# A change to a kernel

A Trainium2 kernel in raw Bass. Each change is traced through the code before it is run; then its result is given, and at the end why.

## The inputs

From the reference program:

~~~python
D_MODEL = 1024
BATCH = 1
SEQ = 512
DEPTH = 1
GLA_HEADS = 4
GLA_KEY_DIM = D_MODEL // 2
GLA_VALUE_DIM = D_MODEL
GLA_HEAD_K = GLA_KEY_DIM // GLA_HEADS
GLA_HEAD_V = GLA_VALUE_DIM // GLA_HEADS
GATE_RANK = 16
GATE_NORMALIZER = 16.0
CHUNK = 64
POOL_GROUPS = 4
POOL_WIDTH = D_MODEL // 2
POOL_GROUP_W = POOL_WIDTH // POOL_GROUPS
POOL_OUT_GROUP_W = D_MODEL // POOL_GROUPS
POOL_WINDOWS = (2, 4, 8, 16)
N_BRANCHES = 2
D_FF = -(-8 * D_MODEL // (3 * 256)) * 256
IN_WIDTH = 2 * GLA_KEY_DIM + 2 * GLA_VALUE_DIM + 2 * GATE_RANK + POOL_WIDTH + N_BRANCHES * D_MODEL
EPS = 1e-6
ATTN_HEADS = 8
ATTN_HEAD_DIM = 64
ATTN_WIDTH = ATTN_HEADS * ATTN_HEAD_DIM
DILATED_PATTERNS = ((128, 1), (512, 4), (2048, 16))
ATTN_BLOCK = 128
N_BUCKETS = 32
MAX_DISTANCE = 2048
NEG_INF = -1e30
HGRN_HEADS = 8
HGRN_KEY_DIM = 128
HGRN_VAL_DIM = 128
HGRN_FDIM = HGRN_HEADS * HGRN_KEY_DIM
HGRN_WIDTH = HGRN_HEADS * HGRN_VAL_DIM
HGRN_CHUNK = 64
_drawn_inputs = setup_inputs
def setup_inputs(seed=0):
    out = dict(first_inputs(seed))
    for name, value in second_inputs(seed + 1).items():
        if name != "x":
            out[name + "_2"] = value
    return out
def setup_inputs(seed=0):
    import zlib
    import numpy as np
    out = dict(_drawn_inputs(seed))
    spreads = {}
    factors = {'b_decay_fwd': 5.754,
     'b_decay_bwd': 5.541,
     'gla_norm': 3.584,
     'b_ada_2': 3.353,
     'norm_g_2': 2.896,
     'hgrn_onorm_g_2': 4.064,
     'hgrn_lb_2': 5.58}
    for name, (base, spread) in spreads.items():
        noise = np.random.default_rng([zlib.crc32(name.encode()), seed]).standard_normal(out[name].shape)
        drawn = base * np.exp(spread * noise) if base else spread * noise
        out[name] = __import__('jax').numpy.asarray(drawn.astype(out[name].dtype))
    for name, factor in factors.items():
        out[name] = (out[name] * factor).astype(out[name].dtype)
    return out
~~~

## The kernel

This version passes the check below. Parts that the changes do not touch are left out, as marked.

~~~python
import concourse.bass as bass
from concourse import mybir
from contextlib import ExitStack
import numpy as np
P = 128
DM = 1024
L = 512
KT = DM // P
TT = L // P
GLA_HEADS, DK, DV, CHUNK = 4, 128, 256, 64
NCH = L // CHUNK
RANK = 16
POOL_WINDOWS = (2, 4, 8, 16)
NG = len(POOL_WINDOWS)
PAD = 8
# ... lines 16 to 21 stand in the diff
PATTERNS = ((128, 1), (512, 4), (2048, 16))
NEG_INF = -1e30
EPS = 1e-6
LEVELS = 7
BW = 640
# ... lines 27 to 36 left out
U_LR, U_HEAD, U_C, U_POOL, U_BR, U_OUT = 0, 1, 17, 23, 24, 28
U_FIN, U_FOUT, U_ATT, U_HG, U_G2 = 32, 54, 70, 78, 94
U_BA, U_BB, U_OUT2, U_END = 102, 104, 108, 112
def first_tile(u):
# ... lines 41 to 46 left out
    if u <= U_ATT:
# ... lines 48 to 53 left out
def shape_constants():
    f = np.float32
    ident = np.eye(P, dtype=f)
# ... lines 57 to 82 left out
def build(nc, inp, out):
# ... lines 84 to 88 left out
    def at(name, kb, shape, dt=f32):
        return nc.alloc_sbuf_tensor_at(name, shape, dt, offset=BASE + int(kb * KB))
    raw = at("raw", 0, [P, 2, 16 * P])
    whi = at("whi", 16, [P, 2, 16 * P], f32r)
    wlo = at("wlo", 32, [P, 2, 16 * P], f32r)
    hhi = at("hhi", 48, [P, KT, L], f32r)
    hlo = at("hlo", 64, [P, KT, L], f32r)
# ... lines 96 to 98 left out
    ident = at("ident", S0, [P, P])
# ... lines 100 to 111 left out
    amax = at("amax", S0 + 3.75, [P, 2, TT])
    xss, xrs = amax[:, 0, :], amax[:, 1, :]
    aden = at("aden", S0 + 4, [P, 2, TT])
    dec = at("dec", S0 + 4.25, [P, 2, NCH])
    relb = at("relb", S0 + 4.375, [P, A_HEADS])
    tick = at("tick", S0 + 3.4375, [1, 8])
    A0 = 101.5
# ... lines 119 to 159 left out
    oa = at("oa", A0, [P, AW // P, L])
    ob = at("ob", A0 + 8, [P, KT, L])
    sga = at("sga", A0 + 24, [P, KT, L])
    sgb = at("sgb", A0 + 40, [P, KT, L])
    aq, ak = at("aq", A0 + 56, [P, L]), at("ak", A0 + 58, [P, L])
    av, az = at("av", A0 + 60, [P, L]), at("az", A0 + 62, [P, L])
# ... lines 166 to 172 stand in the diff
    hw = at("hw", A0 + 68, [P, LEVELS, L])
    hqe, hkd = at("hqe", A0 + 82, [P, L]), at("hkd", A0 + 84, [P, L])
    hkT = at("hkT", A0 + 86, [P, TT, P])
    hit = at("hit", A0 + 88, [P, TT, P])
    hsc = at("hsc", A0 + 90, [P, TT, P])
# ... lines 178 to 186 left out
    bias_dram = nc.dram_tensor("bias_scratch", (A_HEADS, BW), f32, kind="Internal").ap()
    ctx = ExitStack()
    with ctx:
        acc = [ctx.enter_context(nc.psum_tensor(f"acc{b}", [P, L], f32)) for b in range(4)]
        M = [ctx.enter_context(nc.psum_tensor(f"mid{b}", [P, L], f32)) for b in range(4)]
        def sem(name):
            return ctx.enter_context(nc.semaphore(name))
        s_acc_free = [sem(f"acc_free{b}") for b in range(4)]
        s_unit_in = [sem(f"unit_in{b}") for b in range(2)]
        s_ada_in = [sem(f"ada_in{b}") for b in range(2)]
        s_a_out = sem("a_out")
        s_a_tr = sem("a_tr")
        s_acc_full = sem("acc_full")
# ... lines 200 to 217 left out
        s_aexp = sem("aexp")
        s_amax = sem("amax")
        s_aprob = sem("aprob")
        s_apt = sem("apt")
        s_apv = sem("apv")
        s_arec = sem("arec")
        s_av_tr = sem("av_tr")
        s_avt = sem("avt")
# ... lines 226 to 284 left out
        s_logit = sem("logit")
# ... lines 286 to 320 left out
        s_score = sem("score")
        s_silu_c = sem("silu_c")
        s_unit_hi = sem("unit_hi")
        s_unit_lo = sem("unit_lo")
# ... lines 325 to 339 left out
        s_y_tr = sem("y_tr")
        def later(n):
            return not isinstance(n, int) or n > 0
        def nth(n):
# ... lines 344 to 349 stand in the diff
            return t[:, ds(k, 1)] if not isinstance(k, int) else t[:, k:k + 1]
        def vtile(v):
            return v.rearrange("p (a b) -> p a b", b=P)
        def used_before(u, lin=None):
# ... lines 354 to 356 left out
        def split_hi(act, u, slot, n=16 * P, lin=None):
            act.wait_ge(s_unit_in[slot], unit_count(u, slot))
            if later(used_before(u, lin)):
                act.wait_ge(s_acc_full, used_before(u, lin))
            nc.scalar.activation(whi[:, slot, 0:n], raw[:, slot, 0:n], ACT.Copy).then_inc(s_unit_hi, 1)
        def split_lo(pool, u, slot, n=16 * P):
            pool.wait_ge(s_unit_hi, u + 1)
            nc.gpsimd.tensor_tensor(wlo[:, slot, 0:n], raw[:, slot, 0:n], whi[:, slot, 0:n].bitcast(f32),
                                    ALU.subtract).then_inc(s_unit_lo, 1)
        def unit_count(u, slot):
            return 32 * (u // 2 + 1) if isinstance(u, int) else (u - slot) * 16 + 32
        def raw_free(sp, u):
            if later(u - 1):
                sp.wait_ge(s_unit_lo, u - 1)
        def pe_tile(bank, slot, j, nk, ncol, xh, xl):
            for k in range(nk):
                h = whi[:, slot, k * ncol + j * P:k * ncol + (j + 1) * P]
                lo = wlo[:, slot, k * ncol + j * P:k * ncol + (j + 1) * P]
                nc.tensor.matmul(acc[bank][:, :], h, xh[:, k, :], start=(k == 0), stop=False)
# ... lines 376 to 381 stand in the diff
                for k in range(KT):
                    h, lo = whi[:, slot, k * DV:(k + 1) * DV], wlo[:, slot, k * DV:(k + 1) * DV]
                    xs = slice(t * P, (t + 1) * P)
                    nc.tensor.matmul(o, xh[:, k, xs], h, start=(k == 0), stop=False)
                    nc.tensor.matmul(o, xh[:, k, xs], lo, start=False, stop=False)
                    last = nc.tensor.matmul(o, xl[:, k, xs], h, start=False, stop=(k == KT - 1))
            last.then_inc(s_acc_full, 1)
        def kview(w, c0, n):
            return w.rearrange("(k p) n -> p k n", p=P)[:, :, ds(c0, n)]
        def rawk(slot, nk, ncol, j0=0, n=None):
            return raw[:, slot, 0:nk * ncol].rearrange("p (k n) -> p k n", k=nk)[:, :, j0:j0 + (n or ncol)]
        def TL(u0, c, per=0, i=0):
            t = first_tile(u0) + c
            if isinstance(i, int):
                t += per * i
                return t % 4, t + 1, t // 4
            return t % 4, t + 1 + i * per, t // 4 + i * (per // 4)
        def moved(u0, c, per=0, i=0):
            b, _, free = TL(u0, c, per, i)
            return s_acc_free[b], free + 1
        w_in, w_in2 = inp["w_in"][0], inp["w_in_2"][0]
        w_fin, w_fout = inp["w_ffn_in"][0], inp["w_ffn_out"][0]
        def bias_load(eng, i):
            eng.dma_start(abias[:, :, :], bass.AP(tensor=bias_dram.tensor, offset=i * (2 * BW),
                                                  ap=[[1, P], [BW, 2], [1, L]])).then_inc(s_bias_in, 32)
# ... lines 407 to 417 left out
        def _(sp):
            def load(u, slot, src, nk=KT, ncol=2 * P):
                raw_free(sp, u)
                sp.dma_start(rawk(slot, nk, ncol), src).then_inc(s_unit_in[slot], 32)
            def load_pair(u, slot, w, ca, cb):
                raw_free(sp, u)
                sp.dma_start(rawk(slot, KT, 2 * P, 0, P), kview(w, ca, P)).then_inc(s_unit_in[slot], 16)
                sp.dma_start(rawk(slot, KT, 2 * P, P, P), kview(w, cb, P)).then_inc(s_unit_in[slot], 16)
            xn = inp["x"][0].rearrange("(t p) d -> t p d", p=P)
            sp.dma_start(ident[:, :], inp["ident"]).then_inc(s_id_in, 16)
# ... lines 428 to 509 left out
        def _(act):
            A = nc.scalar.activation
            LN_EXP = "natural_log_exp_and_others"
# ... lines 513 to 535 left out
            for t in range(TT):
# ... lines 537 to 539 left out
                A(nsq[:, :, :].rearrange("p a n -> p (a n)"), xnat[:, t, :], ACT.Square,
                  accum_out=xss[:, t:t + 1]).then_inc(s_x_rms, 1)
# ... lines 542 to 555 left out
            b, full, _ = TL(U_LR, 0)
# ... lines 557 to 583 left out
            def head_evict_qk(h):
                for c, dst, sc in ((0, gq, DK ** -0.5), (1, gk, 1.0)):
                    b, full, _ = TL(U_HEAD, c, 8, h)
# ... lines 587 to 590 left out
            def head_evict_ga(h):
                for c in range(2):
                    b, full, _ = TL(U_HEAD, 2 + c, 8, h)
                    act.wait_ge(s_acc_full, full)
                    A(cols(sig_ga, h * 2 + c), acc[b][:, :], ACT.Sigmoid).then_inc(s_acc_free[b], 1)
            def head_evict_v(h):
                for c in range(2):
                    b, full, _ = TL(U_HEAD, 4 + c, 8, h)
# ... lines 599 to 602 left out
            def head_evict_r(h):
                for c in range(2):
                    b, full, _ = TL(U_HEAD, 6 + c, 8, h)
# ... lines 606 to 660 left out
            for j in range(2):
                split_hi(act, U_C + j + 1, (U_C + j + 1) % 2)
                for c in range(2):
                    b, full, _ = TL(U_C, 2 * j + c)
# ... lines 665 to 669 left out
            for j in range(4):
# ... lines 671 to 680 left out
                for c in range(2):
                    b, full, _ = TL(U_C, 4 + 2 * j + c)
# ... lines 683 to 690 left out
            for j in range(4):
                split_hi(act, U_BR + j + 1, (U_BR + j + 1) % 2)
                for c in range(2):
                    k = 2 * j + c
                    act.wait_ge(s_merged, k + 1)
                    A(mhi[:, k, :], sig_ga[:, k, :], ACT.Copy).then_inc(s_merge_hi, 1)
            act.wait_ge(s_merge_lo, KT)
            for j in range(4):
                for k in (2 * j, 2 * j + 1):
                    act.wait_ge(s_x_tr, k + 1)
                    A(xres[:, k, :], M[k % 4][:, :], ACT.Copy).then_inc(s_x_res, 1)
                split_hi(act, U_OUT + j + 1, (U_OUT + j + 1) % 2)
                for k in (2 * j, 2 * j + 1):
                    act.wait_ge(*moved(U_OUT, k))
# ... lines 705 to 708 left out
            def ffn_tile(i, j):
                b, full, _ = TL(U_FIN, 2 * j, 4, i)
                act.wait_ge(s_acc_full, full)
                A(fsg[:, j, :], acc[b][:, :], ACT.Sigmoid).then_inc(s_f_sig, 1)
                bu, _, free = TL(U_FIN, 2 * j + 1, 4, i)
                act.wait_ge(s_acc_free[bu], free + 1)
                A(cols(ahi, i * 2 + j), faa[:, j, :], ACT.Copy).then_inc(s_f_hi, 1)
# ... lines 716 to 724 left out
            with act.Fori(0, 4) as i:
                for j in range(4):
                    v = U_FOUT + 1 + j
                    split_hi(act, v + i * 4, v % 2, FT // 2 * P if j < 3 else 16 * P, lin=first_tile(v - 1) + i * 4)
                    if j % 2:
                        k = i * 2 + j // 2
                        act.wait_ge(*moved(U_FOUT, j, 4, i))
                        act.wait_ge(s_norm_acc, k + nth(1))
                        A(fsg[:, 0, :], cols(xres, k), ACT.Square).then_inc(s_norm_sq, 1)
                        act.wait_ge(s_mid_acc, k + 1)
                        A(fsg[:, 1, :], cols(xres, k), ACT.Square, scale=col(vcol, k + R_NFIN)).then_inc(s_mid_sq, 1)
            def att_split(i, j):
                v = U_ATT + 1 + j
                split_hi(act, v + i * 2, v % 2, lin=first_tile(v - 1) + i * 4)
            nc.scalar.preload_act_table_set(LN_EXP)
            act.wait_ge(s_eps, 2)
            act.wait_ge(s_mid_sum, 1)
            A(nsq[:, 1, :], M[1][:, :], ACT.Ln, bias=eps2_col[:, :]).then_inc(s_mid_step, 1)
            act.wait_ge(s_mid_step, 2)
            A(nsq[:, 1, :], nsq[:, 1, :], ACT.Exp, scale=-0.5).then_inc(s_mid_step, 1)
            norm_rs(1)
            act.wait_ge(s_mod, 3)
            norm_hi(1, att_split, shift=True)
            def att_copy(i, c, dst, scale=1.0):
                b, full, _ = TL(U_ATT, c, 4, i)
                act.wait_ge(s_acc_full, full)
                A(dst[:, :], acc[b][:, :], ACT.Copy, scale=scale).then_inc(s_acc_free[b], 1)
            def att_evict0(i, first=False):
                if later(i):
                    act.wait_ge(s_score, i * 8)
                att_copy(i, 0, aq, AE ** -0.5)
                att_copy(i, 1, ak)
            def att_evict1(i):
                if later(i):
                    act.wait_ge(s_av_tr, i)
                att_copy(i, 2, av)
                b, full, _ = TL(U_ATT, 3, 4, i)
                act.wait_ge(s_acc_full, full)
                if later(i):
                    act.wait_ge(s_a_out, i + 1)
# ... lines 765 to 806 stand in the diff
            def hg_evict_f(h):
                b, full, _ = TL(U_HG, 1, 4, h)
                act.wait_ge(s_acc_full, full)
                if later(h):
                    act.wait_ge(s_h_b, h)
                A(hf[:, :], acc[b][:, :], ACT.Sigmoid).then_inc(s_acc_free[b], 1)
            def hg_evict_q(h):
                b, full, _ = TL(U_HG, 0, 4, h)
                act.wait_ge(s_acc_full, full)
                if later(h):
                    act.wait_ge(s_h_op, h * 2)
                    act.wait_ge(s_h_w, h * 7)
                    act.wait_ge(s_h_score, h * 8 - 7)
                A(hq[:, :], acc[b][:, :], ACT.Sigmoid).then_inc(s_hq_sig, 1)
# ... lines 821 to 832 stand in the diff
                act.wait_ge(s_h_fg, g * 2 + 2)
                A(hf[:, :], hf[:, :], ACT.Ln).then_inc(s_h_ln, 1)
                act.wait_ge(s_h_df, g * 8 + 1)
                A(hkd[:, :], hkd[:, :], ACT.Exp).then_inc(s_h_ex, 1)
                act.wait_ge(s_h_b, g + 1)
                A(dec[:, 0, 0:TT], hb[:, :].rearrange("p (n c) -> p n c", c=P)[:, :, P - 1], ACT.Exp)\
                    .then_inc(s_h_ex, 1)
                for lev in range(LEVELS):
                    act.wait_ge(s_h_df, g * 8 + 2 + lev)
                    A(hw[:, lev, :], hw[:, lev, :], ACT.Exp).then_inc(s_h_lex, 1)
            def hg_query(g):
                if later(g):
                    act.wait_ge(s_h_o, g)
                A(hqe[:, :], hb[:, :], ACT.Exp).then_inc(s_h_ex, 1)
            def hg_copies(g):
                act.wait_ge(s_h_itr, g + 1)
                A(hit[:, :, :].rearrange("p t v -> p (t v)"), M[0][:, :], ACT.Copy).then_inc(s_h_cp, 1)
                act.wait_ge(s_h_ktr, g + 1)
                A(hkT[:, :, :].rearrange("p t k -> p (t k)"), M[1][:, :], ACT.Copy).then_inc(s_h_cp, 1)
            def hg_square(g):
                act.wait_ge(s_h_o, g + 1)
                A(hsq[:, :], M[2][:, :], ACT.Square).then_inc(s_h_sq, 1)
            def hg_rs(g):
                act.wait_ge(s_h_sum, g + 1)
# ... lines 857 to 867 stand in the diff
                A((sga if k < KT else sgb)[:, k % KT, :], acc[b][:, :], ACT.Sigmoid).then_inc(s_acc_free[b], 1)
            def hg_iteration(g, last=False):
                hg_factors(g)
                hg_evict_i(g)
                if later(g):
# ... lines 873 to 875 left out
                else:
                    hg_split(g + 1, 0)
                if later(g):
# ... lines 879 to 888 left out
                else:
                    hg_split(g + 1, 1)
# ... lines 891 to 894 left out
            with act.Fori(1, H_HEADS - 1) as g:
# ... lines 896 to 898 left out
            for j in range(2, 8):
# ... lines 900 to 904 left out
                if j == 5:
                    act.wait_ge(s_h_out, H_HEADS + 1)
                    for k in range(AW // P):
                        A(oahi[:, k, :], oa[:, k, :], ACT.Copy).then_inc(s_oa_hi, 1)
            for k in range(KT):
                A(hhi[:, k, :], ob[:, k, :], ACT.Copy).then_inc(s_ob_hi, 1)
            for u in range(U_BA, U_OUT2):
                split_hi(act, u + 1, (u + 1) % 2)
                if u >= U_BB:
                    for c in range(2):
                        k = 2 * (u - U_BB) + c
                        act.wait_ge(s_merge2, k + 1)
                        A(nhi[:, k, :], sgb[:, k, :], ACT.Copy).then_inc(s_n_hi, 1)
            def out_tile(k):
                act.wait_ge(*moved(U_OUT2, k))
                norm_square(2, k)
                A(yT[:, k, :], xres[:, k, :], ACT.Copy, scale=vcol[:, R_FG + k:R_FG + k + 1]).then_inc(s_yT, 1)
# ... lines 922 to 927 left out
            nc.scalar.preload_act_table_set(LN_EXP)
            act.wait_ge(s_norm_sum, 3)
            A(xss, M[3][:, 0:TT], ACT.Ln, bias=eps_col[:, :]).then_inc(s_norm_ln, 1)
            act.wait_ge(s_norm_ln, 3)
            A(xrs, xss, ACT.Exp, scale=-0.5).then_inc(s_norm_rs, 1)
            act.wait_ge(s_norm_rs, 3)
            act.wait_ge(s_y_nat, KT)
            for t in (2, 3):
                A(ynat[:, t, :], ynat[:, t, :], ACT.Copy, scale=xrs[:, t:t + 1]).then_inc(s_y_act, 1)
# ... lines 937 to 944 stand in the diff
            V.memset(eps2_col[:, :], EPS * EPS).then_inc(s_eps, 1)
            V.memset(one_col[:, :], 1.0).then_inc(s_means, 1)
            for t, width in ((mean_dm, DM), (mean_dv, DV), (mean_p, P)):
                V.memset(t[:, :], 1.0 / width).then_inc(s_means, 1)
# ... lines 949 to 953 left out
            def norm_add(n, k):
# ... lines 955 to 959 left out
                V.tensor_tensor(nacc[:, :], nacc[:, :], nsq[:, k % 2, :], ALU.add).then_inc(s_norm_acc, 1)
            def norm_split(n, g, rs=nrs, shift=False):
                def low(k):
                    dve.wait_ge(s_norm_hi, nth(n + 1) + k + 1)
                    h = hhi[:, k, :].bitcast(f32)
                    if shift:
                        V.scalar_tensor_tensor(hlo[:, k, :], nht[:, k % 2, :], mod[:, k:k + 1], h, ALU.add,
                                               ALU.subtract).then_inc(s_norm_lo, 1)
                    else:
                        V.tensor_tensor(hlo[:, k, :], nht[:, k % 2, :], h, ALU.subtract).then_inc(s_norm_lo, 1)
# ... lines 970 to 981 left out
            for k in range(KT):
                dve.wait_ge(s_norm_hi, k + 1)
                V.scalar_tensor_tensor(hlo[:, k, :], x_bank(k)[:, :], vcol[:, R_NM + k:R_NM + k + 1],
                                       hhi[:, k, :].bitcast(f32), ALU.mult, ALU.subtract).then_inc(s_norm_lo, 1)
            dve.wait_ge(s_vcol, 1)
            for i in range(8):
                dve.wait_ge(s_la_abs, i + 1)
                V.tensor_scalar(lt[:, 1, i % 2, :], M[i % 4][:, :], vcol[:, R_BF + i:R_BF + i + 1], 0.0,
                                ALU.add, ALU.min).then_inc(s_la_min, 1)
# ... lines 991 to 997 left out
                V.tensor_tensor_scan(o, rst[:, :], a, 0.0, ALU.mult, ALU.add).then_inc(s_b_ready, 1)
# ... lines 999 to 1007 left out
            V.tensor_tensor(lbt[:, 5, :], lbt[:, 3, :], lbt[:, 4, :], ALU.add).then_inc(s_lb, 1)
            dve.wait_ge(s_lb, 5)
            V.reciprocal(lbt[:, 5, :], lbt[:, 5, :]).then_inc(s_lb, 1)
# ... lines 1011 to 1013 left out
            V.tensor_scalar(lbt[:, 1, :], lbt[:, 0, :], -1.0, 1.0, ALU.mult, ALU.add).then_inc(s_lb, 1)
            def gla_derive(h):
                dve.wait_ge(*moved(U_HEAD, 0, 8, h))
# ... lines 1017 to 1032 left out
            def head_r(h):
                for c in range(2):
                    b, _, _ = TL(U_HEAD, 6 + c, 8, h)
# ... lines 1036 to 1063 left out
            def gla_final(g):
# ... lines 1065 to 1068 left out
                for j in range(2):
                    b, _, free = TL(U_HEAD, 6 + j, 8, g)
# ... lines 1071 to 1127 left out
            for k in range(KT):
                b, full, free = TL(U_POOL, k)
# ... lines 1130 to 1136 left out
            for k in range(KT):
                b, full, free = TL(U_BR, k)
# ... lines 1139 to 1147 left out
            for k in range(KT):
                b, full, free = TL(U_OUT, k)
# ... lines 1150 to 1155 left out
            def ada_tile(n, slot):
                w = ada[:, slot, :, :]
                dve.wait_ge(s_ada_in[slot], (n - slot) * 8 + 16)
# ... lines 1159 to 1161 left out
                V.tensor_tensor(w[:, 0:4, :], w[:, 0:4, :], w[:, 4:8, :], ALU.add).then_inc(s_ada_step, 1)
                dve.wait_ge(s_ada_step, n * 3 + 2)
                V.tensor_tensor(w[:, 0:2, :], w[:, 0:2, :], w[:, 2:4, :], ALU.add).then_inc(s_ada_step, 1)
                dve.wait_ge(s_ada_step, n * 3 + 3)
                V.tensor_tensor(w[:, 0, :], w[:, 0, :], w[:, 1, :], ALU.add).then_inc(s_ada_sum, 1)
            dve.wait_ge(s_silu_c, 1)
            with dve.Fori(0, FT // 2) as i:
                for j in range(2):
                    ada_tile(i * 2 + j, j)
                    bg, _, gfree = TL(U_FIN, 2 * j, 4, i)
                    bu, full, ufree = TL(U_FIN, 2 * j + 1, 4, i)
                    dve.wait_ge(s_f_sig, i * 2 + j + 1)
                    V.tensor_tensor(fsg[:, j, :], fsg[:, j, :], acc[bg][:, :], ALU.mult)\
                        .then_inc(s_acc_free[bg], 1)
                    dve.wait_ge(s_acc_full, full)
                    dve.wait_ge(s_acc_free[bg], gfree + 1)
                    V.tensor_tensor(faa[:, j, :], fsg[:, j, :], acc[bu][:, :], ALU.mult)\
                        .then_inc(s_acc_free[bu], 1)
# ... lines 1180 to 1186 left out
            def ffn_out(i):
                for j in range(4):
                    b, full, _ = TL(U_FOUT, j, 4, i)
                    dve.wait_ge(s_acc_full, full)
                    if j:
                        dve.wait_ge(s_acc_free[(b - 1) % 4], TL(U_FOUT, j - 1, 4, i)[2] + 1)
                    x = cols(xres, i * 2 + j // 2)
                    V.tensor_tensor(x, x, acc[b][:, :], ALU.add).then_inc(s_acc_free[b], 1)
                    if j % 2:
# ... lines 1196 to 1198 left out
                        V.tensor_tensor(faa[:, 0, :], faa[:, 0, :], fsg[:, 0, :], ALU.add).then_inc(s_norm_acc, 1)
                        dve.wait_ge(s_mid_sq, k + 1)
                        dve.wait_ge(s_mid_acc, k + 1)
                        V.tensor_tensor(faa[:, 1, :], faa[:, 1, :], fsg[:, 1, :], ALU.add).then_inc(s_mid_acc, 1)
# ... lines 1203 to 1206 left out
            V.tensor_tensor(mod[:, :], M[2][:, 0:24], vcol[:, R_ADA:R_ADA + 24], ALU.add).then_inc(s_mod, 1)
            dve.wait_ge(s_mod, 1)
            V.scalar_tensor_tensor(g2_col, mod[:, KT:2 * KT], 1.0, vcol[:, R_NG2:R_NG2 + KT], ALU.add, ALU.mult)\
# ... lines 1210 to 1212 left out
            with dve.Fori(1, 4) as i:
# ... lines 1214 to 1216 left out
            V.scalar_tensor_tensor(fsg[:, 0, :], faa[:, 0, :], EPS, faa[:, 1, :], ALU.mult, ALU.add)\
                .then_inc(s_mid_step, 1)
            dve.wait_ge(s_mid_step, 3)
            dve.wait_ge(s_mod, 3)
            norm_split(1, lambda k: small[:, k:k + 1], nsq[:, 1, :], shift=True)
            dve.wait_ge(s_norm_rs, 2)
            dve.wait_ge(s_norm_ht, nth(1) + KT)
# ... lines 1224 to 1263 stand in the diff
                att_head_pair(i - 1)
                att_z(i)
            att_head_pair(A_HEADS // 2 - 1)
            V.memset(hrst[:, :], 1.0).then_inc(s_hrst, 1)
            dve.wait_ge(s_hrst, 1)
            V.memset(hrst[:, :].rearrange("p (n c) -> p n c", c=P)[:, :, 0], 0.0).then_inc(s_hrst, 1)
            def hg_gate(dst, sigmoid, c, h):
                b, _, _ = TL(U_HG, c, 4, h)
                dve.wait_ge(sigmoid, h + 1)
                V.tensor_tensor(dst[:, :], dst[:, :], acc[b][:, :], ALU.mult).then_inc(s_acc_free[b], 1)
            def hg_factors(g):
                dve.wait_ge(*moved(U_HG, 0, 4, g))
                dve.wait_ge(*moved(U_HG, 1, 4, g))
                dve.wait_ge(s_lb, 8)
                V.tensor_scalar(hf[:, :], hf[:, :], col(lbt[:, 1, :], g), col(lbt[:, 0, :], g), ALU.mult, ALU.add)\
                    .then_inc(s_h_fg, 1)
                dve.wait_ge(s_h_fg, g * 2 + 1)
                V.tensor_scalar(hk[:, :], hf[:, :], -1.0, 1.0, ALU.mult, ALU.add).then_inc(s_h_fg, 1)
                dve.wait_ge(s_h_ln, g + 1)
                dve.wait_ge(s_hrst, 2)
                V.tensor_tensor_scan(hb[:, :], hrst[:, :], hf[:, :], 0.0, ALU.mult, ALU.add).then_inc(s_h_b, 1)
# ... lines 1285 to 1341 left out
            def hg_final(g):
# ... lines 1343 to 1346 left out
                b, _, free = TL(U_HG, 3, 4, g)
# ... lines 1348 to 1373 left out
            for k in range(KT):
                b, full, _ = TL(U_BA, k)
# ... lines 1376 to 1378 left out
            for k in range(KT):
                b, full, free = TL(U_BB, k)
# ... lines 1381 to 1395 left out
            for k in range(KT):
                for m in {4: (0, 1), 5: (2,), 6: (3,), 7: (4, 5)}.get(k, ()):
                    y_evict(m)
                b, full, _ = TL(U_OUT2, k)
# ... lines 1400 to 1410 left out
        def _(pool):
# ... lines 1412 to 1437 left out
        def _(pe):
            mm = nc.tensor.matmul
            def tile(u0, c, slot, j, per=0, i=0, nk=KT, ncol=2 * P, xh=hhi, xl=hlo):
                b, _, free = TL(u0, c, per, i)
                if later(free):
                    pe.wait_ge(s_acc_free[b], free)
                pe_tile(b, slot, j, nk, ncol, xh, xl)
            def unit_as_ready(u0, slot, ready, base, per=2, xh=hhi, xl=hlo, nk=KT):
                banks = []
                for j in range(per):
                    b, _, free = TL(u0, j)
# ... lines 1449 to 1459 left out
            def units(u0, n, xh=hhi, xl=hlo, nk=KT, ncol=2 * P, ready=None, base=0):
                per = ncol // P
                for m in range(n):
                    pe.wait_ge(s_unit_lo, u0 + m + 1)
                    if m == 0 and ready is not None:
                        unit_as_ready(u0, u0 % 2, ready, base, per, xh, xl, nk)
                        continue
                    for j in range(per):
                        tile(u0, per * m + j, (u0 + m) % 2, j, nk=nk, ncol=ncol, xh=xh, xl=xl)
# ... lines 1469 to 1490 left out
            b, _, _ = TL(U_LR, 0)
# ... lines 1492 to 1548 left out
            def gla_out(g):
                pe.wait_ge(s_gst, g * 14 + 14)
                for j in range(2):
                    js = slice(j * P, (j + 1) * P)
                    for t in range(TT):
                        mm(M[j][:, t * P:(t + 1) * P], gv[:, t, js], ga_sc[:, t, :], start=(t == 0), stop=False,
                           skip_group_check=True)
# ... lines 1556 to 1558 left out
                    for n in range(NCH - 1):
                        last = mm(M[j][:, n * CHUNK:(n + 1) * CHUNK], st[:, 1, NCH - 2 - n, js],
                                  qe[:, 1, n * CHUNK:(n + 1) * CHUNK], start=False, stop=(n == NCH - 2),
                                  skip_group_check=True)
# ... lines 1563 to 1566 left out
            def head_values(h, c):
                b, _, free = TL(U_HEAD, 4 + c, 8, h)
# ... lines 1569 to 1599 left out
            pe.wait_ge(s_unit_lo, U_C + 1 + 1)
# ... lines 1601 to 1603 left out
            for m in range(2, 6):
                pe.wait_ge(s_unit_lo, U_C + m + 1)
# ... lines 1606 to 1611 left out
            pe.wait_ge(s_unit_lo, U_POOL + 1)
            for gr_ in range(NG):
                pe.wait_ge(s_p_lo, gr_ + 1)
                for j in range(2):
                    b, _, free = TL(U_POOL, 2 * gr_ + j)
                    if later(free):
                        pe.wait_ge(s_acc_free[b], free)
                    ws = slice(gr_ * 2 * P + j * P, gr_ * 2 * P + (j + 1) * P)
                    mm(acc[b][:, :], whi[:, 1, ws], phi[:, gr_, :], start=True, stop=False)
                    mm(acc[b][:, :], whi[:, 1, ws], plo[:, gr_, :], start=False, stop=False)
                    mm(acc[b][:, :], wlo[:, 1, ws], phi[:, gr_, :], start=False, stop=True)\
                        .then_inc(s_acc_full, 1)
# ... lines 1624 to 1635 left out
            def ada_tile(n, slot):
                pe.wait_ge(s_ada_sum, n + 1)
                mm(M[2][:, ds(n, 1)], ada[:, slot, 0, :], one_col[:, :], start=True, stop=True,
                   skip_group_check=True).then_inc(s_ada_used, 1)
            norm_mean(0)
            def gate_up(i, j):
                pe.wait_ge(s_unit_lo, i * 2 + U_FIN + j + 1)
# ... lines 1643 to 1645 left out
            units(U_FIN, 1, ready=s_norm_lo, base=nth(1))
            ada_tile(0, 0)
            gate_up(0, 1)
            with pe.Fori(1, FT // 2) as i:
                for j in range(2):
                    gate_up(i, j)
            def ffn_out(i, j):
                half = FT // 2
                ks = slice(j % 2 * half, (j % 2 + 1) * half)
                pe.wait_ge(s_unit_lo, i * 4 + U_FOUT + j + 1)
# ... lines 1656 to 1658 left out
            for j in range(4):
                ffn_out(0, j)
            ada_tile(FT, 0)
            ada_tile(FT + 1, 1)
            with pe.Fori(1, 4) as i:
# ... lines 1664 to 1730 stand in the diff
            def hg_scores(g):
                if isinstance(g, int) and g == 0:
                    pe.wait_ge(s_a_out, A_HEADS // 2 + 1)
                pe.wait_ge(s_h_out, g + 1)
                pe.wait_ge(s_h_rs, g + 1)
                pe.wait_ge(*moved(U_HG, 2, 4, g))
                for t in range(TT):
                    last = nc.tensor.transpose(M[0][:, t * P:(t + 1) * P], hi_[:, t * P:(t + 1) * P], ident[:, :])
                last.then_inc(s_h_itr, 1)
                pe.wait_ge(s_h_op, g * 2 + 1)
                for t in range(TT):
                    last = nc.tensor.transpose(M[1][:, t * P:(t + 1) * P], hkd[:, t * P:(t + 1) * P], ident[:, :])
                last.then_inc(s_h_ktr, 1)
                for n in range(LEVELS + 1):
                    if n == 0:
                        pe.wait_ge(*moved(U_HG, 0, 4, g))
# ... lines 1747 to 1753 left out
                    for t in range(TT):
                        ts = slice(t * P, (t + 1) * P)
                        if n == 0:
                            last = mm(M[2][:, ts], hk[:, ts], hq[:, ts], start=True, stop=True)
# ... lines 1758 to 1762 left out
                for n in range(TT - 1):
                    last = mm(M[3][:, n * P:(n + 1) * P], hkT[:, n, :], hit[:, n, :], start=True, stop=True)
                last.then_inc(s_h_kv, 1)
            def hg_out(g):
# ... lines 1767 to 1769 left out
                for t in range(TT):
                    mm(M[2][:, t * P:(t + 1) * P], hit[:, t, :], hsc[:, t, :], start=(t == 0), stop=False,
                       skip_group_check=True)
                for t in range(1, TT):
                    last = mm(M[2][:, t * P:(t + 1) * P], hst[:, t - 1, :], hqe[:, t * P:(t + 1) * P], start=False,
                              stop=(t == TT - 1), skip_group_check=True)
                last.then_inc(s_h_o, 1)
            def hg_sum(g):
                pe.wait_ge(s_h_sq, g + 1)
                mm(M[3][:, :], mean_p[:, :], hsq[:, :], start=True, stop=True).then_inc(s_h_sum, 1)
            def hg_iteration(g, u0=None):
                if u0 is None:
                    u, base, h = (g + 1) * 2 + U_HG, U_HG, g + 1
                else:
                    u, base, h = u0, u0, 0
                pe.wait_ge(s_unit_lo, u + 1)
                tile(base, 0, 0, 0, 4, h)
                if later(g):
                    hg_sum(g - 1)
                tile(base, 1, 0, 1, 4, h)
                pe.wait_ge(s_unit_lo, u + 2)
                tile(base, 2, 1, 0, 4, h)
# ... lines 1792 to 1798 stand in the diff
            hg_iteration(H_HEADS - 1, U_G2)
            pe.wait_ge(s_unit_lo, U_G2 + 3)
            tile(U_G2, 4, 0, 0)
            hg_sum(H_HEADS - 1)
            tile(U_G2, 5, 0, 1)
            units(U_G2 + 3, 5)
            units(U_BA, 2, oahi, oalo, nk=AW // P, ncol=L, ready=s_oa_lo)
            units(U_BB, 4, ready=s_ob_lo)
            def y_transpose(k):
# ... lines 1808 to 1810 left out
                for t in range(TT):
                    last = nc.tensor.transpose(M[k % 3][:, t * P:(t + 1) * P], yT[:, k, t * P:(t + 1) * P], ident[:, :])
                last.then_inc(s_y_tr, 1)
            units(U_OUT2, 2, nhi, nlo, ready=s_n_lo)
# ... lines 1815 to 1817 left out
            pe.wait_ge(s_unit_lo, U_OUT2 + 3)
# ... lines 1819 to 1822 left out
            pe.wait_ge(s_unit_lo, U_OUT2 + 4)
# ... lines 1824 to 1830 left out
            for t in range(TT):
                last = mm(M[3][:, t:t + 1], nacc[:, t * P:(t + 1) * P], mean_dm[:, 0:1], start=True, stop=True,
                          skip_group_check=True)
# ... lines 1834 to 1853 left out
~~~

## The check

Each version is built for the chip and then run in the instruction-level simulator with its race detector on. The run must end, and the outputs must be finite and agree with the reference within bounds. A version can fail by a data race, a semaphore race, a deadlock, NaN or inf, wrong values, a read of memory that it has not written, or a refusal by the build. The simulator fills memory that was never written with NaN and refuses most reads of bytes that still belong to an earlier tile.

## Change 1, to the kernel above

~~~diff
--- before.py
+++ after.py
@@ -16,6 +16,7 @@
 D_FF = 2816
 FT = D_FF // P
 A_HEADS, AE = 8, 64
+Q_ORDER = (3, 0, 2, 1)
 AW = A_HEADS * AE
 H_HEADS = 8
 N_BUCKETS, MAX_DISTANCE = 32, 2048
@@ -166,7 +167,7 @@
     avt = at("avt", A0 + 64, [P, TT, P])
     abias = at("abias", A0 + 66, [P, 2, L])
     apr = at("apr", A0 + 70, [P, 2, TT, L])
-    apt = at("apt", A0 + 86, [P, TT, L])
+    apt = [at(f"apt{a}", A0 + 86 + 8 * a, [P, TT, L]) for a in range(2)]
     hq, hf = at("hq", A0 + 56, [P, L]), at("hf", A0 + 58, [P, L])
     hi_, hz = at("hi_", A0 + 60, [P, L]), at("hz", A0 + 62, [P, L])
     hk, hb = at("hk", A0 + 64, [P, L]), at("hb", A0 + 66, [P, L])
@@ -344,6 +345,8 @@
             return n * KT
         def x_bank(k):
             return acc[k] if k < 4 else M[k - 4]
+        def score_bank(q, a):
+            return {3: (a, 0), 2: (2 + a, 0), 0: (2 + a, 3 * P), 1: (a, 0)}[q]
         def cols(t, k):
             return t[:, ds(k, 1), :].rearrange("p a n -> p (a n)") if not isinstance(k, int) else t[:, k, :]
         def col(t, k):
@@ -376,6 +379,15 @@
                 nc.tensor.matmul(acc[bank][:, :], h, xl[:, k, :], start=False, stop=False)
                 last = nc.tensor.matmul(acc[bank][:, :], lo, xh[:, k, :], start=False, stop=(k == nk - 1))
             last.then_inc(s_acc_full, 1)
+        def pe_part(bank, slot, j, k0, k1):
+            for k in range(k0, k1):
+                ws = slice(k * 2 * P + j * P, k * 2 * P + (j + 1) * P)
+                nc.tensor.matmul(acc[bank][:, :], whi[:, slot, ws], hhi[:, k, :], start=(k == 0), stop=False)
+                nc.tensor.matmul(acc[bank][:, :], whi[:, slot, ws], hlo[:, k, :], start=False, stop=False)
+                last = nc.tensor.matmul(acc[bank][:, :], wlo[:, slot, ws], hhi[:, k, :], start=False,
+                                        stop=(k == KT - 1))
+            if k1 == KT:
+                last.then_inc(s_acc_full, 1)
         def pe_values(bank, slot, pair, xh, xl):
             for t in (2 * pair, 2 * pair + 1):
                 o = acc[bank][:, (t % 2) * DV:(t % 2 + 1) * DV]
@@ -765,42 +777,42 @@
                 A(az[:, :], acc[b][:, :], ACT.Sigmoid).then_inc(s_az_sig, 1)
             def att_vt(g):
                 act.wait_ge(s_av_tr, g + 1)
-                A(avt[:, :, :].rearrange("p t v -> p (t v)"), M[3][:, :], ACT.Copy).then_inc(s_avt, 1)
-            def att_exp(g, a):
-                for q in range(TT):
+                A(avt[:, :, :].rearrange("p t v -> p (t v)"), M[1][:, :], ACT.Copy).then_inc(s_avt, 1)
+            def att_exp(g):
+                for m, q in enumerate(Q_ORDER):
                     n = (q + 1) * P
-                    act.wait_ge(s_amax, g * 8 + a * 4 + q + 1)
-                    A(apr[:, a, q, 0:n], apr[:, a, q, 0:n], ACT.Exp, bias=amax[:, a, q:q + 1],
-                      accum_out=aden[:, a, q:q + 1]).then_inc(s_aexp, 1)
-            def att_pt(g, a):
-                act.wait_ge(s_apv, g * 2 + a + 1)
-                for q in range(TT):
-                    act.wait_ge(s_a_tr, g * 8 + a * 4 + q + 1)
-                    A(apt[:, 0:q + 1, q * P:(q + 1) * P], M[q % 3][:, 0:(q + 1) * P].rearrange("p (j c) -> p j c", c=P),
-                      ACT.Copy).then_inc(s_apt, 1)
+                    act.wait_ge(s_amax, g * TT + m + 1)
+                    for a in range(2):
+                        A(apr[:, a, q, 0:n], apr[:, a, q, 0:n], ACT.Exp, bias=amax[:, a, q:q + 1],
+                          accum_out=aden[:, a, q:q + 1]).then_inc(s_aexp, 1)
+            def att_pt(g):
+                if later(g):
+                    act.wait_ge(s_apv, g + 1)
+                for m, q in enumerate(Q_ORDER):
+                    for a in range(2):
+                        act.wait_ge(s_a_tr, g * 8 + (2 * m + a + 1, 5 + a, 5 + a, 8)[m])
+                        b, c0 = score_bank(q, a) if q != 1 else (0, a * 2 * P)
+                        A(apt[a][:, 0:q + 1, q * P:(q + 1) * P],
+                          M[b][:, c0:c0 + (q + 1) * P].rearrange("p (j c) -> p j c", c=P), ACT.Copy)\
+                            .then_inc(s_apt, 1)
             att_evict0(0)
             att_split(0, 1)
             att_evict1(0)
-            def att_iteration(i, units):
-                g = i - 1
-                if units:
-                    att_split(i, 0)
-                att_vt(g)
-                att_exp(g, 0)
-                att_pt(g, 0)
-                if units:
-                    att_evict0(i)
-                    att_split(i, 1)
-                att_exp(g, 1)
-                if units:
-                    act.wait_ge(s_logit, i * 8)
-                    bias_load(act, i)
-                att_pt(g, 1)
-                if units:
-                    att_evict1(i)
+            def att_softmax(i):
+                att_split(i, 0)
+                nc.scalar.preload_act_table_set(LN_EXP)
+                att_exp(i - 1)
+            def att_iteration(i):
+                att_softmax(i)
+                att_evict0(i)
+                act.wait_ge(s_logit, i * 8)
+                bias_load(act, i)
+                att_split(i, 1)
+                att_pt(i - 1)
+                att_vt(i - 1)
+                att_evict1(i)
             with act.Fori(1, A_HEADS // 2) as i:
-                att_iteration(i, True)
-            att_iteration(A_HEADS // 2, False)
+                att_iteration(i)
             def hg_split(h, j):
                 v = U_HG + 1 + j
                 split_hi(act, v + h * 2, v % 2, lin=first_tile(v - 1) + h * 4)
@@ -821,12 +833,16 @@
             def hg_evict_i(g):
                 b, full, _ = TL(U_HG, 2, 4, g)
                 act.wait_ge(s_acc_full, full)
+                if not later(g):
+                    act.wait_ge(s_av_tr, A_HEADS // 2)
                 A(hi_[:, :], acc[b][:, :], ACT.Copy).then_inc(s_acc_free[b], 1)
             def hg_evict_z(g):
                 b, full, _ = TL(U_HG, 3, 4, g)
                 act.wait_ge(s_acc_full, full)
                 if later(g):
                     act.wait_ge(s_h_out, g + 1)
+                else:
+                    act.wait_ge(s_a_out, A_HEADS // 2 + 1)
                 A(hz[:, :], acc[b][:, :], ACT.Sigmoid).then_inc(s_hz_sig, 1)
             def hg_factors(g):
                 nc.scalar.preload_act_table_set(LN_EXP)
@@ -857,11 +873,13 @@
                 A(hrs[:, :], M[3][:, :], ACT.Ln, bias=eps_col[:, :]).then_inc(s_h_rl, 1)
                 act.wait_ge(s_h_rl, g + 1)
                 A(hrs[:, :], hrs[:, :], ACT.Exp, scale=-0.5).then_inc(s_h_rs, 1)
-            act.wait_ge(s_a_out, A_HEADS // 2 + 1)
-            hg_split(0, 0)
+            att_softmax(A_HEADS // 2)
+            act.wait_ge(s_score, A_HEADS // 2 * 8)
             hg_evict_q(0)
             hg_evict_f(0)
             hg_split(0, 1)
+            att_pt(A_HEADS // 2 - 1)
+            att_vt(A_HEADS // 2 - 1)
             def gate_evict(k):
                 b, full, _ = TL(U_G2, k)
                 act.wait_ge(s_acc_full, full)
@@ -937,8 +955,8 @@
         @block.vector
         def _(dve):
             V = nc.vector
-            def hold():
-                V.memset(tick[:, 0:1], 0.0)
+            def hold(a=0):
+                V.memset(tick[:, a * 6:a * 6 + 1], 0.0)
             for n, started in enumerate((s_gfin, s_a_out, s_apv, s_h_out, s_h_rs)):
                 V.memset(tick[:, n + 1:n + 2], 0.0).then_inc(started, 1)
             V.memset(eps_col[:, :], EPS).then_inc(s_eps, 1)
@@ -1224,40 +1242,40 @@
             for k in range(KT):
                 V.scalar_tensor_tensor(xres[:, k, :], xres[:, k, :], vcol[:, R_NFIN + k:R_NFIN + k + 1], nrs[:, :],
                                        ALU.mult, ALU.mult).then_inc(s_x_mid, 1)
-            def att_logits(g, a):
+            def att_logits(g):
                 dve.wait_ge(s_bias_in, g * 32 + 32)
-                for q in range(TT):
+                for m, q in enumerate(Q_ORDER):
                     n = (q + 1) * P
-                    dve.wait_ge(s_score, g * 8 + a * 4 + q + 1)
-                    hold()
-                    V.tensor_tensor_reduce(out=apr[:, a, q, 0:n], in0=M[q][:, 0:n], in1=abias[:, a, n - 1::-1],
-                                           scale=1.0, scalar=NEG_INF, op0=ALU.add, op1=ALU.max,
-                                           accum_out=amax[:, a, q:q + 1]).then_inc(s_logit, 1)
-                    dve.wait_ge(s_logit, g * 8 + a * 4 + q + 1)
-                    V.tensor_scalar(amax[:, a, q:q + 1], amax[:, a, q:q + 1], -1.0, None, ALU.mult)\
-                        .then_inc(s_amax, 1)
-            def att_normalise(g, a):
-                for q in range(TT):
+                    for a in range(2):
+                        b, c0 = score_bank(q, a)
+                        dve.wait_ge(s_score, g * 8 + 2 * max(m, 2 * (m == 1)) + a + 1)
+                        hold(a)
+                        V.tensor_tensor_reduce(out=apr[:, a, q, 0:n], in0=M[b][:, c0:c0 + n],
+                                               in1=abias[:, a, n - 1::-1], scale=1.0, scalar=NEG_INF, op0=ALU.add,
+                                               op1=ALU.max, accum_out=amax[:, a, q:q + 1]).then_inc(s_logit, 1)
+                    dve.wait_ge(s_logit, g * 8 + 2 * m + 2)
+                    V.tensor_scalar(amax[:, :, q], amax[:, :, q], -1.0, None, ALU.mult).then_inc(s_amax, 1)
+            def att_normalise(g):
+                for m, q in enumerate(Q_ORDER):
                     n = (q + 1) * P
-                    dve.wait_ge(s_aexp, g * 8 + a * 4 + q + 1)
-                    V.reciprocal(aden[:, a, q:q + 1], aden[:, a, q:q + 1]).then_inc(s_arec, 1)
-                    dve.wait_ge(s_arec, g * 8 + a * 4 + q + 1)
-                    V.tensor_scalar(apr[:, a, q, 0:n], apr[:, a, q, 0:n], aden[:, a, q:q + 1], None, ALU.mult)\
-                        .then_inc(s_aprob, 1)
+                    dve.wait_ge(s_aexp, g * 8 + 2 * m + 2)
+                    V.reciprocal(aden[:, :, q], aden[:, :, q]).then_inc(s_arec, 1)
+                    dve.wait_ge(s_arec, g * TT + m + 1)
+                    for a in range(2):
+                        V.tensor_scalar(apr[:, a, q, 0:n], apr[:, a, q, 0:n], aden[:, a, q:q + 1], None, ALU.mult)\
+                            .then_inc(s_aprob, 1)
             def att_out(g):
-                dve.wait_ge(s_apv, g * 2 + 3)
+                dve.wait_ge(s_apv, g + 2)
                 b, _, free = TL(U_ATT, 3, 4, g)
                 dve.wait_ge(s_acc_free[b], free + 1)
-                V.tensor_tensor(cols(oa, g), az[:, :], M[3][:, :], ALU.mult).then_inc(s_a_out, 1)
+                V.tensor_tensor(cols(oa, g), az[:, :], M[2][:, :], ALU.mult).then_inc(s_a_out, 1)
             def att_z(i):
                 b, _, _ = TL(U_ATT, 3, 4, i)
                 dve.wait_ge(s_az_sig, i + 1)
                 V.tensor_tensor(az[:, :], az[:, :], acc[b][:, :], ALU.mult).then_inc(s_acc_free[b], 1)
             def att_head_pair(g):
-                att_logits(g, 0)
-                att_normalise(g, 0)
-                att_logits(g, 1)
-                att_normalise(g, 1)
+                att_logits(g)
+                att_normalise(g)
                 att_out(g)
             att_z(0)
             with dve.Fori(1, A_HEADS // 2) as i:
@@ -1664,67 +1682,77 @@
                 for j in range(4):
                     ffn_out(i, j)
             norm_mean(1)
+            def tile_part(c, slot, j, i, k0, k1):
+                b, _, free = TL(U_ATT, c, 4, i)
+                if k0 == 0:
+                    pe.wait_ge(s_acc_free[b], free)
+                pe_part(b, slot, j, k0, k1)
+            def att_scores(g, first, end):
+                if first == 0:
+                    pe.wait_ge(*moved(U_ATT, 0, 4, g))
+                    pe.wait_ge(*moved(U_ATT, 1, 4, g))
+                for m in range(first, end):
+                    q = Q_ORDER[m]
+                    for a in range(2):
+                        b, c0 = score_bank(q, a)
+                        r = slice(a * AE, (a + 1) * AE)
+                        if q == 0 and a == 0:
+                            pe.wait_ge(s_a_out, g + 1)
+                        if m == 3:
+                            pe.wait_ge(s_logit, g * 8 + a + 1)
+                        mm(M[b][:, c0:c0 + (q + 1) * P], aq[r, q * P:(q + 1) * P], ak[r, 0:(q + 1) * P], start=True,
+                           stop=True).then_inc(s_score, 1)
+            def att_transposes(g, first, end):
+                for m in range(first, end):
+                    q = Q_ORDER[m]
+                    for a in range(2):
+                        b, c0 = score_bank(q, a) if q != 1 else (0, a * 2 * P)
+                        pe.wait_ge(s_aprob, g * 8 + 2 * m + a + 1)
+                        if m == 0:
+                            pe.wait_ge(s_logit, g * 8 + 8)
+                        if m == 3:
+                            pe.wait_ge(s_apt, g * 8 + 1)
+                        for j in range(q + 1):
+                            last = nc.tensor.transpose(M[b][:, c0 + j * P:c0 + (j + 1) * P],
+                                                       apr[:, a, q, j * P:(j + 1) * P], ident[:, :])
+                        last.then_inc(s_a_tr, 1)
             def att_values(g):
-                pe.wait_ge(s_a_out, g + 1)
+                pe.wait_ge(s_apt, g * 8 + 2)
                 pe.wait_ge(*moved(U_ATT, 2, 4, g))
                 for t in range(TT):
-                    last = nc.tensor.transpose(M[3][:, t * P:(t + 1) * P], av[:, t * P:(t + 1) * P], ident[:, :])
+                    last = nc.tensor.transpose(M[1][:, t * P:(t + 1) * P], av[:, t * P:(t + 1) * P], ident[:, :])
                 last.then_inc(s_av_tr, 1)
-            def att_scores(g, a):
-                pe.wait_ge(*moved(U_ATT, 0, 4, g))
-                pe.wait_ge(*moved(U_ATT, 1, 4, g))
-                r = slice(a * AE, (a + 1) * AE)
-                for q in range(TT):
-                    if a == 0 and q == 3:
-                        pe.wait_ge(s_avt, g + 1)
-                    if a == 1 and q < 3:
-                        pe.wait_ge(s_apt, g * 8 + (4, 2, 3)[q])
-                    mm(M[q][:, 0:(q + 1) * P], aq[r, q * P:(q + 1) * P], ak[r, 0:(q + 1) * P], start=True, stop=True)\
-                        .then_inc(s_score, 1)
-            def att_transposes(g, a):
-                for q in range(TT):
-                    pe.wait_ge(s_aprob, g * 8 + a * 4 + q + 1)
-                    if q == 3:
-                        pe.wait_ge(s_apt, g * 8 + a * 4 + 1)
-                    for j in range(q + 1):
-                        last = nc.tensor.transpose(M[q % 3][:, j * P:(j + 1) * P], apr[:, a, q, j * P:(j + 1) * P],
-                                                   ident[:, :])
-                    last.then_inc(s_a_tr, 1)
-            def att_pv(g, a):
-                pe.wait_ge(s_apt, g * 8 + a * 4 + 4)
-                pe.wait_ge(s_logit, g * 8 + 8)
-                r = slice(a * AE, (a + 1) * AE)
+            def att_pv(g):
+                pe.wait_ge(s_apt, g * 8 + 8)
+                pe.wait_ge(s_avt, g + 1)
                 for j in range(TT):
-                    last = mm(M[3][r, j * P:L], avt[:, j, r], apt[:, j, j * P:L], start=(j == 0), stop=(j == TT - 1))
+                    for a in range(2):
+                        r = slice(a * AE, (a + 1) * AE)
+                        last = mm(M[2][r, j * P:L], avt[:, j, r], apt[a][:, j, j * P:L], start=(j == 0),
+                                  stop=(j == TT - 1), skip_group_check=True)
                 last.then_inc(s_apv, 1)
-            def att_iteration(i, with_units, attend):
+            def att_iteration(i):
                 g = i - 1
-                if with_units and attend:
-                    pe.wait_ge(s_unit_lo, i * 2 + U_ATT + 1)
-                    tile(U_ATT, 0, 0, 0, 4, i)
-                if attend:
-                    att_values(g)
-                    att_scores(g, 0)
-                if with_units and attend:
-                    tile(U_ATT, 1, 0, 1, 4, i)
-                if attend:
-                    att_transposes(g, 0)
-                    att_scores(g, 1)
-                if with_units:
-                    pe.wait_ge(s_unit_lo, i * 2 + U_ATT + 1 + 1)
-                    tile(U_ATT, 2, 1, 0, 4, i)
-                if attend:
-                    att_pv(g, 0)
-                    att_transposes(g, 1)
-                if with_units:
-                    tile(U_ATT, 3, 1, 1, 4, i)
-                if attend:
-                    att_pv(g, 1)
+                pe.wait_ge(s_unit_lo, i * 2 + U_ATT + 1)
+                tile(U_ATT, 0, 0, 0, 4, i)
+                att_scores(g, 0, 3)
+                tile_part(1, 0, 1, i, 0, KT // 2)
+                att_scores(g, 3, 4)
+                tile_part(1, 0, 1, i, KT // 2, KT)
+                pe.wait_ge(s_unit_lo, i * 2 + U_ATT + 2)
+                tile(U_ATT, 2, 1, 0, 4, i)
+                att_transposes(g, 0, 3)
+                tile_part(3, 1, 1, i, 0, KT // 2)
+                att_transposes(g, 3, 4)
+                att_values(g)
+                tile_part(3, 1, 1, i, KT // 2, KT)
+                att_pv(g)
             units(U_ATT, 1, ready=s_norm_lo, base=nth(2))
-            att_iteration(0, True, False)
-            with pe.Fori(1, A_HEADS // 2) as i:
-                att_iteration(i, True, True)
-            att_iteration(A_HEADS // 2, False, True)
+            pe.wait_ge(s_unit_lo, U_ATT + 2)
+            tile(U_ATT, 2, 1, 0, 4)
+            tile(U_ATT, 3, 1, 1, 4)
+            with pe.Fori(1, A_HEADS // 2 + 1) as i:
+                att_iteration(i)
             def right_halves(t, lev):
                 half = 1 << lev
                 return t.rearrange("p (n c) -> p n c", c=2 * half)[:, :, half:]
@@ -1792,7 +1820,6 @@
                 hg_scores(g)
                 tile(base, 3, 1, 1, 4, h)
                 hg_out(g)
-            units(U_HG, 2)
             hg_iteration(0)
             with pe.Fori(1, H_HEADS - 1) as g:
                 hg_iteration(g)
~~~

### Trace

1. The hunks, in order.
- `Q_ORDER = (3, 0, 2, 1)`.
- `apt` becomes two tiles, at A0+86 and A0+94, 8 KiB each.
- `score_bank`: q3 to M[a] col 0; q2 to M[2+a] col 0; q0 to M[2+a] col 384; q1 to M[a] col 0.
- `pe_part`: a half tile, incrementing `s_acc_full` at the end only.
- ACT: `att_vt` reads M[1]; `att_exp` and `att_pt` cover both heads; new order; two waits move into `hg_evict_i/z`; the last pair interleaves with the first hg units.
- DVE: `hold(a)`; logits and normalise cover both heads; `att_out` reads M[2].
- PE: new scores, transposes, values (M[1]), pv (M[2]); the loop runs i=1..4; `units(U_HG, 2)` is removed.

2. Unit and tile counts. U_ATT=70, U_HG=78. At i=4 PE waits `s_unit_lo` 79 and 80, units 78 and 79, and TL(U_ATT,c,4,4) is the first hg tile set. `att_split(4,0)` splits unit 79, as `hg_split(0,0)` did. `att_split(3,1)` splits 78. The counts agree.

3. Scores against readers, g=0. `s_score` order: 1,2 q3 (M0,M1); 3,4 q0 (M2,M3 col 384); 5,6 q2 (M2,M3); 7,8 q1 (M0,M1). DVE waits `2*max(m,2*(m==1))+a+1`: m0 1,2; m1 5,6; m2 5,6; m3 7,8. The q0 read of M2 therefore follows the q2 write to M2. A `start=True` clears bits and not data, so q0 survives. q1 into M[a] waits `s_logit >= g*8+a+1`, the q3 read of that bank. With g=1, q3 into M0/M1 follows pv(0) on PE, which waited `s_apt` 8 and `s_avt` 1. q0 into M2 waits `s_a_out >= g+1`, which is att_out(g-1) given the initial increment. M3's last reader is att_pt, covered by the same pv wait. Each pair is ordered.

4. Row tiles. a=0 and a=1 use partitions 0-63 and 64-127, so they are different row tiles. The Trainium skill, "PSUM — Partial Sum Buffer", warns that two row tiles must not write one bank together. Here a=0 always writes M0 or M2, and a=1 writes M1 or M3. pv writes M2 in disjoint quadrants (`r`), each with its own `start=(j==0)`; j=0 covers columns 0:512. Groups in different quadrants are independent.

5. Transposes. The m0 transposes wait `s_logit` g*8+8, so all logit reads are done. `s_a_tr` order: 1 M0, 2 M1, 3 M2, 4 M3, 5 M2, 6 M3, 7 and 8 M0 (cols 0:256 and 256:512). ACT waits: m0 1,2; m1 5,6; m2 5,6; m3 8. No copy overlaps a PE write in its bank. The m3 transposes wait `s_apt` g*8+1 (the M0 copy). `att_values` into M1 waits g*8+2 (the M1 copy). pv into M2 waits g*8+8. All closed.

6. Semaphore recounts. `s_apv` starts at 1 and gains one per pair. `att_pt` waits g+1, pv(g-1); `att_out` waits g+2, pv(g). `s_amax` and `s_arec` gain 4 per pair, waited `g*TT+m+1`. `s_aexp` is waited `2m+2`, both heads. `avt` overwrite: `att_vt(g)` follows `att_pt(g)`'s `s_apv` wait on ACT. At g=0, `later(g)` is true for the loop register i-1, and 1 is met by the initial increment. `amax` and `apr` rewrites in logits(g+1) follow `att_out(g)`, which waited pv(g), downstream of exp and transposes.

7. Deadlock, trip i. ACT: split(i,0), exp(g), evict0(i), bias, split(i,1), pt, vt, evict1.
- split(i,0) waits `s_acc_full >= first_tile(70+2i-... )`, precisely lin = first_tile(70)+4i: all tiles of trip i-1 are done. No cycle.
- exp m3 needs score 7,8. PE issues them after half of tile 1, whose bank was freed in evict0(i-1). No dependence on later ACT work.
- evict0(i) waits `s_score` 8i and tiles 0,1, which are issued without dependence on later ACT work.
- split(i,1) has lin first_tile(71)+4i: tiles 0,1 of trip i. Met.
- Tile 2 needs unit 71+2i, already split. Its bank was freed by evict1(i-1).
- Transposes need `s_aprob`, from exp. The m3 transposes need `s_apt` 1, from pt, reachable.
- pt m3 needs tr 8, issued after half of tile 3, whose bank is freed by `att_z(i-1)`; DVE runs that before head_pair(g).
- evict1(i) waits `s_a_out` i+1, att_out(g), after pv, which needs pt and vt, both earlier on ACT.
No cycle forms.

8. Aliases in the last pair (g=3). hq=aq, hf=ak, hi_=av, hz=az. hq/hf are written after `s_score >= 32`. hi_ waits `s_av_tr` 4; hz waits `s_a_out` 5. The removed block-level `s_a_out` wait also guarded hk/hb (A0+64..68), hw (68..82), hqe/hkd (82..86), hkT/hit/hsc (86..92). DVE writers come after `att_head_pair(3)` in program order, whose `att_out` waited pv(3). ACT's exps of hkd and hw wait DVE semaphores; hqe follows the `s_h_b` wait; hkT/hit follow PE `hg_scores`, which waits `s_a_out` 5. `hrst` addresses are left out; DVE writes it after `att_out`.

9. Tail deadlock. ACT: `hg_evict_q(0)` reads tile 0 and signals `s_hq_sig`; its bank is freed by DVE `hg_gate`, after head_pair(3). `hg_evict_f(0)` and `hg_split(0,1)` need tiles 0,1 only. Then pt and vt follow. PE's trip 4 finishes pv without the tile-0 bank, since `att_scores(3)` waits on trip-3 tiles. `raw_free` and the pool split order are by unit number, unchanged.

10. PSUM bank of tile 0 in trip i. It was freed by evict0(i-1). Scores(g) read aq from evict0(g), waited by `moved`; evict0(i) overwrites only after `s_score` 8i. `av`: evict1(i) waits `s_av_tr` i. Ordered.

11. `hold(a)`. `tick[:,0]` and `tick[:,6]` lie inside [1,8]. Repeated memsets of one element: tick0 at m, then at m+1 after waits on `s_logit` 2m+2, from later DVE instructions in a FIFO queue. Before the change one such wait stood between holds too; two holds without a wait between them now use different columns. Does A0+102 (203.5 KiB) fit? BASE is left out; with a 16 KiB base the end is 219.5 KiB, 224768 of 229376 bytes. Other tiles in A0+94..102 are left out; the printed lines show no conflict.

12. Operands. `amax[:, :, q]` is a strided [128,2] fp32 view, legal on DVE; both columns are written before the `s_logit` 2m+2 wait. Logits read one PSUM input. `abias` is reloaded after `s_logit` 8i, and DVE waits `s_bias_in`. pv reads `apt[a][:, j, jP:L]`, written for every q>=j. In a PE `Fori`, `tile_part` waits with a register `free`, as `tile` does.

13. Forecast. No certain fault appears in the printed lines. The riskiest new accesses are the shared M2/M3 banks for q0 and q2, closed by the `max(m, 2*(m==1))` wait and the (5+a) waits in `att_pt`, and the aliasing in the last pair, closed by `s_score` 32, `s_av_tr` 4 and `s_a_out` 5. A residual race through the unseen tiles above A0+94 is possible. The version is expected to pass.

Verdict before the run: it passes the check (chance of passing: 66 in 100).

### Result

The version passed the check. It also gave the right result on a Trainium2 chip.

## Why change 1 passed

A near version failed with a data race:

~~~text
PsumBankConflict: PSUM bank conflict (core 0): DVE READ(mid2) and the earlier PE WRITE(mid2) both use PSUM bank 6, partitions 0-31, and nothing orders them: the earlier instruction is PE instruction #3760 and engine DVE is only synchronized with PE instructions through #3758.
Prior Instruction I-5902 :  PE Matmult out=[dt.float32@mid2_set+384:[[512, 128], [1, 128]]] in=[dt.float32@ak_119_set:[[512, 64], [1, 128]], dt.float32@aq_118_set:[[512, 64], [1, 128]]] start_tensor_calc=True stop_tensor_calc=True tile_size=(64, 128) tile_position=(0, 0)  update:S[score]++1
[cut]
~~~

From that version to this one:

~~~diff
--- before.py
+++ after.py
@@ -17,5 +17,5 @@
 FT = D_FF // P
 A_HEADS, AE = 8, 64
-Q_ORDER = (3, 2, 0, 1)
+Q_ORDER = (3, 0, 2, 1)
 AW = A_HEADS * AE
 H_HEADS = 8
@@ -791,5 +791,5 @@
                 for m, q in enumerate(Q_ORDER):
                     for a in range(2):
-                        act.wait_ge(s_a_tr, g * 8 + 2 * m + a + 1)
+                        act.wait_ge(s_a_tr, g * 8 + (2 * m + a + 1, 5 + a, 5 + a, 8)[m])
                         b, c0 = score_bank(q, a) if q != 1 else (0, a * 2 * P)
                         A(apt[a][:, 0:q + 1, q * P:(q + 1) * P],
@@ -1249,5 +1249,5 @@
                     for a in range(2):
                         b, c0 = score_bank(q, a)
-                        dve.wait_ge(s_score, g * 8 + 2 * m + a + 1)
+                        dve.wait_ge(s_score, g * 8 + 2 * max(m, 2 * (m == 1)) + a + 1)
                         hold(a)
                         V.tensor_tensor_reduce(out=apr[:, a, q, 0:n], in0=M[b][:, c0:c0 + n],
@@ -1697,5 +1697,5 @@
                         b, c0 = score_bank(q, a)
                         r = slice(a * AE, (a + 1) * AE)
-                        if m == 1 and a == 0:
+                        if q == 0 and a == 0:
                             pe.wait_ge(s_a_out, g + 1)
                         if m == 3:
~~~

The weakest place is the sharing of M[2] and M[3] by two query blocks: `score_bank` puts q=2 at columns 0:384 and q=0 at column `3 * P` = 384 of one bank. The deciding rule comes from the Trainium skill, "PSUM — Partial Sum Buffer": two engines on one bank and quadrant collide even at disjoint columns, so a reader must wait for every write that can be in flight to that bank and quadrant.

The near version waited `g * 8 + 2 * m + a + 1` on `s_score` with order (3, 2, 0, 1). The q=2 read of M[2] then passed at count 3, while the q=0 matmul is increment 5. The message names that matmul: a PE write at `mid2_set+384`, 128 columns, from `ak` and `aq`, updating `score`. The DVE reader's instruction is cut from the message, but DVE is ordered only through PE instruction #3758, two before #3760, as count 3 is two before increment 5; that fits the q=2, a=0 `tensor_tensor_reduce` in `att_logits`.

Here `2 * max(m, 2 * (m == 1)) + a + 1` gives 5 and 6 for both m=1 and m=2, the last score writes to M[2] and M[3]. `att_pt` guards its ACT reads of the shared banks the same way, with `5 + a` and `8`; the old `s_a_tr` wait failing is not run. The order change alone would not close the conflict (not run).

The trace in hindsight. Step 3 decided it, with step 5 for the transposes; the counts 5,6 and 8 recompute correctly. Step 1 slips in "two waits move into `hg_evict_i/z`": only the `s_a_out` wait moves, and the `s_av_tr` wait is new. Step 7's "whose bank was freed in evict0(i-1)" holds from the first trip on, since `att_evict0(0)` stands before the ACT loop. Steps 8 (`hrst`), 9 (`hg_gate` calls, pool split) and 11 (a guessed 16 KiB BASE, unseen tiles at A0+94..102) rested on left-out lines. Step 11's argument for the `hold` memsets leaned on the earlier code. The pass settles, for the simulator, the space for the second `apt` tile and the residual race doubted in step 13.

To carry over. When a change packs two results into disjoint columns of one PSUM bank, check that each DVE or ACT read waits for the semaphore count of the last PE write that can be in flight to that bank and quadrant, not only for the write of its own columns.
